# A change to a kernel

A Trainium2 kernel in Tile. Each change is traced through the code before it is run; then its result is given, and at the end why.

## The inputs

From the reference program:

~~~python
D_MODEL = 1024
BATCH = 1
SEQ = 1024
DEPTH = 1
N_MIXERS = 2
EXPAND = 2
D_INNER = EXPAND * D_MODEL
SSD_HEAD_DIM = 64
SSD_HEADS = D_INNER // SSD_HEAD_DIM
SSD_GROUPS = 8
SSD_STATE = 128
SSD_CONV = 5
SSD_CHUNK = 128
CONV_DIM = D_INNER + 2 * SSD_GROUPS * SSD_STATE
SSD_IN = D_INNER + CONV_DIM + 2 * SSD_HEADS
POOL_WINDOWS = (2, 4, 8, 16)
POOL_GROUPS = len(POOL_WINDOWS)
POOL_GROUP_DIM = D_INNER // POOL_GROUPS
POOL_IN = 2 * D_INNER
EPS = 1e-6
DT_MIN = 1e-3
DT_MAX = 1e-1
kernel_name = "bidir_ssd_pool_hybrid"
_drawn_inputs = setup_inputs
def setup_inputs(seed: int = 0) -> dict:
    key = jax.random.key(seed)
    ks = jax.random.split(key, 20)
    n_ssd = len(range(0, DEPTH, N_MIXERS))
    n_pool = DEPTH - n_ssd
    f32 = jnp.float32
    x = jax.random.normal(ks[0], (BATCH, SEQ, D_MODEL), f32)
    norm_w = 1.0 + 0.02 * jax.random.normal(ks[1], (DEPTH, D_MODEL), f32)
    ssd_w_in = jax.random.normal(ks[2], (n_ssd, D_MODEL, SSD_IN), f32) * D_MODEL ** -0.5
    ssd_conv_w = jax.random.normal(ks[3], (n_ssd, SSD_CONV, CONV_DIM), f32) * SSD_CONV ** -0.5
    ssd_conv_b = 0.02 * jax.random.normal(ks[4], (n_ssd, CONV_DIM), f32)
    dt0 = jnp.exp(jax.random.uniform(ks[5], (n_ssd, 2, SSD_HEADS), f32,
                                     math.log(DT_MIN), math.log(DT_MAX)))
    ssd_dt_bias = dt0 + jnp.log(-jnp.expm1(-dt0))
    ssd_a_log = jnp.log(jax.random.uniform(ks[6], (n_ssd, 2, SSD_HEADS), f32, 1.0, 16.0))
    ssd_d = 1.0 + 0.1 * jax.random.normal(ks[7], (n_ssd, SSD_HEADS), f32)
    ssd_norm_w = 1.0 + 0.02 * jax.random.normal(ks[8], (n_ssd, D_INNER), f32)
    ssd_w_out = jax.random.normal(ks[9], (n_ssd, D_INNER, D_MODEL), f32) * D_INNER ** -0.5
    pool_w_in = jax.random.normal(ks[10], (n_pool, D_MODEL, POOL_IN), f32) * D_MODEL ** -0.5
    pool_mix_w = jax.random.normal(ks[11], (n_pool, POOL_GROUPS, POOL_GROUP_DIM, POOL_GROUP_DIM),
                                   f32) * POOL_GROUP_DIM ** -0.5
    pool_scale = 1.0 + 0.1 * jax.random.normal(ks[12], (n_pool, D_INNER), f32)
    pool_w_out = jax.random.normal(ks[13], (n_pool, D_INNER, D_MODEL), f32) * D_INNER ** -0.5
    final_norm_w = 1.0 + 0.02 * jax.random.normal(ks[14], (D_MODEL,), f32)
    return {"x": x, "norm_w": norm_w,
            "ssd_w_in": ssd_w_in, "ssd_conv_w": ssd_conv_w, "ssd_conv_b": ssd_conv_b,
            "ssd_dt_bias": ssd_dt_bias, "ssd_a_log": ssd_a_log, "ssd_d": ssd_d,
            "ssd_norm_w": ssd_norm_w, "ssd_w_out": ssd_w_out,
            "pool_w_in": pool_w_in, "pool_mix_w": pool_mix_w, "pool_scale": pool_scale,
            "pool_w_out": pool_w_out, "final_norm_w": final_norm_w}
def setup_inputs(seed=0):
    import zlib
    import numpy as np
    out = dict(_drawn_inputs(seed))
    spreads = {}
    factors = {}
    for name, (base, spread) in spreads.items():
        noise = np.random.default_rng([zlib.crc32(name.encode()), seed]).standard_normal(out[name].shape)
        drawn = base * np.exp(spread * noise) if base else spread * noise
        out[name] = __import__('jax').numpy.asarray(drawn.astype(out[name].dtype))
    for name, factor in factors.items():
        out[name] = (out[name] * factor).astype(out[name].dtype)
    return out
~~~

## The kernel

This version passes the check below.

~~~python
from contextlib import ExitStack
import concourse.bass as bass
import concourse.tile as tile
from concourse import bass_utils, mybir
from concourse.masks import make_identity
from concourse._compat import with_exitstack
F32 = mybir.dt.float32
R32 = mybir.dt.float32r
U32 = mybir.dt.uint32
AF = mybir.ActivationFunctionType
ALU = mybir.AluOpType
P = 128
L = 1024
DM = 1024
DI = 2048
NK = DM // P
NC = L // P
NG = 8
NH = 32
HG = NH // NG
HD = 64
CW = HG * HD
EPS = 1e-6
X0, B0, C0, DT0 = DI, 2 * DI, 2 * DI + 1024, 2 * DI + 2048
@with_exitstack
def kernel_body(
    ctx: ExitStack,
    tc: tile.TileContext,
    x: bass.AP,
    norm_w: bass.AP,
    w_in: bass.AP,
    conv_w: bass.AP,
    conv_b: bass.AP,
    dt_bias: bass.AP,
    a_log: bass.AP,
    ssd_d: bass.AP,
    ssd_norm_w: bass.AP,
    w_out: bass.AP,
    final_norm_w: bass.AP,
    out: bass.AP,
):
    nc = tc.nc
    PSUM = bass.MemoryType.PSUM
    x = x[0]
    w_in = w_in[0].rearrange("(k p) n -> p k n", p=P)
    w_out = w_out[0].rearrange("(k p) n -> p k n", p=P)
    const = ctx.enter_context(tc.tile_pool(name="const", bufs=1))
    dram = ctx.enter_context(tc.tile_pool(name="dram", bufs=1, space=bass.MemoryType.DRAM))
    ps_ip = ctx.enter_context(tc.tile_pool(name="ps_ip", bufs=2, space=PSUM))
    ps_g = ctx.enter_context(tc.tile_pool(name="ps_g", bufs=4, space=PSUM))
    def pst(name):
        return ps_g.tile([P, 512], F32, tag="g", name=name)
    ident = const.tile([P, P], F32, name="ident")
    make_identity(nc, ident)
    trif = const.tile([P, P], F32, name="trif")
    trib = const.tile([P, P], F32, name="trib")
    ones = const.tile([P, P], F32, name="ones")
    nc.vector.memset(ones, 1.0)
    nc.gpsimd.affine_select(out=trif, in_=ones, compare_op=ALU.is_ge, fill=0.0,
                            base=0, pattern=[[1, P]], channel_multiplier=-1)
    nc.gpsimd.affine_select(out=trib, in_=ones, compare_op=ALU.is_ge, fill=0.0,
                            base=0, pattern=[[-1, P]], channel_multiplier=1)
    neghalf = const.tile([P, 1], F32, name="neghalf")
    nc.vector.memset(neghalf, -0.5)
    fnw = const.tile([P, DM], F32, name="fnw")
    dbc = const.tile([P, NH], F32, name="dbc")
    prm = const.tile([P, 216], F32, name="prm")
    cfb = const.tile([P, 2, NC, NH], F32, name="cfb")
    ecs = const.tile([P, 2, NC, NH], F32, name="ecs")
    wdt = const.tile([P, 2, NC, NH], F32, name="wdt")
    dcy = const.tile([P, 2, NC, NH], F32, name="dcy")
    dtb = const.tile([P, NC, NH], F32, name="dtb")
    rows_d = dram.tile([2 * NC * NH, P], F32, name="rows_d")
    y_d = dram.tile([L, DI], F32, name="y_d")
    def rstd_of(pool, ss, n, eps, name):
        m = pool.tile([P, 1], F32, tag="m1", name=name + "m")
        nc.vector.tensor_scalar(out=m, in0=ss, scalar1=1.0 / n, scalar2=eps,
                                op0=ALU.mult, op1=ALU.add)
        r = pool.tile([P, 1], F32, tag="r1", name=name + "r")
        nc.gpsimd.tensor_tensor(out=r, in0=m, in1=neghalf, op=ALU.pow)
        return r
    main = ExitStack()
    up = main.enter_context(tc.tile_pool(name="up", bufs=1))
    wp = main.enter_context(tc.tile_pool(name="wp", bufs=3))
    cp = main.enter_context(tc.tile_pool(name="cp", bufs=2))
    sp = main.enter_context(tc.tile_pool(name="sp", bufs=2))
    tp = main.enter_context(tc.tile_pool(name="tp", bufs=4))
    uh = up.tile([P, NK, L], R32, name="uh")
    ul = up.tile([P, NK, L], R32, name="ul")
    def load_split(src, kk, n, name):
        raw = wp.tile([P, kk, n], F32, tag="raw", name=name + "r")
        nc.sync.dma_start(out=raw, in_=src)
        hi = wp.tile([P, kk, n], R32, tag="wh", name=name + "h")
        lo = wp.tile([P, kk, n], R32, tag="wl", name=name + "l")
        nc.scalar.copy(hi, raw)
        nc.vector.tensor_tensor(out=lo, in0=raw, in1=hi.bitcast(F32), op=ALU.subtract)
        return hi, lo
    def load_cm(col, name, n=P):
        return load_split(w_in[:, :, col:col + n], NK, n, name)
    def load_z(g):
        return [load_split(w_in[:, 4 * i:4 * i + 4, g * CW:(g + 1) * CW], 4, CW, f"wz{g}_{i}")
                for i in range(2)]
    nwb = cp.tile([P, DM], F32, tag="xc", name="nwb")
    nc.sync.dma_start(out=nwb, in_=norm_w.partition_broadcast(P))
    wz0 = None
    for t in range(NC):
        xt = cp.tile([P, DM], F32, tag="bt", name=f"xt{t}")
        nc.sync.dma_start(out=xt, in_=x[t * P:(t + 1) * P, :])
        if t == 1:
            wz0 = load_z(0)
        sq = cp.tile([P, DM], F32, tag="th", name=f"sq{t}")
        ss = tp.tile([P, 1], F32, tag="ss", name=f"ss{t}")
        nc.scalar.activation(out=sq, in_=xt, func=AF.Square, accum_out=ss)
        r = rstd_of(tp, ss, DM, EPS, f"x{t}")
        u = cp.tile([P, DM], F32, tag="ct", name=f"u{t}")
        nc.vector.scalar_tensor_tensor(out=u, in0=xt, scalar=r, in1=nwb,
                                       op0=ALU.mult, op1=ALU.mult)
        for q in range(2):
            pu = pst(f"pu{t}_{q}")
            for k in range(4):
                nc.tensor.transpose(out=pu[:, k * P:(k + 1) * P],
                                    in_=u[:, (4 * q + k) * P:(4 * q + k + 1) * P],
                                    identity=ident)
            dh = uh[:, 4 * q:4 * q + 4, t * P:(t + 1) * P]
            dl = ul[:, 4 * q:4 * q + 4, t * P:(t + 1) * P]
            pv = pu.rearrange("p (k t) -> p k t", k=4)
            nc.scalar.copy(dh, pv)
            nc.vector.tensor_tensor(out=dl, in0=pv, in1=dh.bitcast(F32), op=ALU.subtract)
    pr = tp.tile([P, 2, P], F32, tag="pr", name="pr", bufs=1)
    cwr = conv_w[0].rearrange("k (t p) -> (k t) p", p=P)
    nc.sync.dma_start(out=pr[:, 0, :], in_=cwr[0:128])
    nc.sync.dma_start(out=pr[0:32, 1, :], in_=cwr[128:160])
    nc.sync.dma_start(out=pr[32:64, 1, :], in_=conv_b[0].rearrange("(t p) -> t p", p=P))
    nc.sync.dma_start(out=pr[64:80, 1, :], in_=ssd_norm_w[0].rearrange("(t p) -> t p", p=P))
    pp = pst("pp")
    nc.tensor.transpose(out=pp[:, 0:128], in_=pr[:, 0, :], identity=ident)
    nc.tensor.transpose(out=pp[:, 128:208], in_=pr[0:80, 1, :], identity=ident[0:80, 0:80])
    nc.vector.tensor_scalar(out=prm[:, 0:192], in0=pp[:, 0:192], scalar1=0.5, scalar2=None,
                            op0=ALU.mult)
    nc.vector.tensor_copy(prm[:, 192:208], pp[:, 192:208])
    nc.sync.dma_start(out=fnw, in_=final_norm_w.rearrange("(o d) -> o d", o=1).partition_broadcast(P))
    nc.sync.dma_start(out=dbc, in_=ssd_d.partition_broadcast(P))
    dtbias = tp.tile([P, 2, NH], F32, tag="dtbias", name="dtbias", bufs=1)
    nc.sync.dma_start(out=dtbias, in_=dt_bias.rearrange("o d h -> o (d h)").partition_broadcast(P))
    abc = tp.tile([P, 2, NH], F32, tag="abc", name="abc", bufs=1)
    nc.sync.dma_start(out=abc, in_=a_log.rearrange("o d h -> o (d h)").partition_broadcast(P))
    gates = {}
    cms = {}
    def z_unit(g, c, wz):
        pz = pst(f"pz{g}_{c}")
        tok = slice(c * P, (c + 1) * P)
        n = 0
        for k in range(NK):
            hi, lo = wz[k // 4]
            for a, b in ((uh, hi), (uh, lo), (ul, hi)):
                nc.tensor.matmul(pz[:, 0:CW], a[:, k, tok], b[:, k % 4, :],
                                 start=n == 0, stop=n == 3 * NK - 1)
                n += 1
        gt = sp.tile([P, CW], F32, tag="gate", name=f"gate{g}_{c}", bufs=10)
        nc.scalar.activation(out=gt, in_=pz[:, 0:CW], func=AF.Tanh, scale=0.5)
        nc.vector.scalar_tensor_tensor(out=gt, in0=gt, scalar=1.0, in1=pz[:, 0:CW],
                                       op0=ALU.add, op1=ALU.mult)
        gates[g, c] = gt
    def cm_matmul(ps, w, m, half):
        hi, lo = w
        tok = slice(half * 512, (half + 1) * 512)
        n = 0
        for k in range(NK):
            for a, b in ((hi, uh), (hi, ul), (lo, uh)):
                nc.tensor.matmul(ps[0:m, tok], a[:, k, :], b[:, k, tok],
                                 start=n == 0, stop=n == 3 * NK - 1)
                n += 1
    def conv(ps, ct, tag, name):
        def w(k):
            return prm[:, k * 32 + ct:k * 32 + ct + 1]
        acc = cp.tile([P, L], F32, tag=tag, name=name)
        nc.scalar.activation(out=acc, in_=ps, func=AF.Identity, scale=w(2),
                             bias=prm[:, 160 + ct:161 + ct])
        for k in (0, 1, 3, 4):
            s = k - 2
            o = slice(max(0, -s), L - max(0, s))
            i = slice(max(0, s), L - max(0, -s))
            nc.vector.scalar_tensor_tensor(out=acc[:, o], in0=ps[:, i], scalar=w(k),
                                           in1=acc[:, o], op0=ALU.mult, op1=ALU.add)
        th = cp.tile([P, L], F32, tag="th", name=name + "t")
        nc.scalar.activation(out=th, in_=acc, func=AF.Tanh)
        nc.vector.scalar_tensor_tensor(out=acc, in0=th, scalar=1.0, in1=acc,
                                       op0=ALU.add, op1=ALU.mult)
        return acc
    def z_units(g, wz=None):
        if wz is None:
            wz = load_z(g)
        for c in range(NC):
            z_unit(g, c, wz)
            yield
    def cm_units(g, names):
        cols = {"x0": (X0 + g * CW, 2 * g, "xc"), "x1": (X0 + g * CW + P, 2 * g + 1, "xc"),
                "B": (B0 + g * P, 16 + g, "bt"), "C": (C0 + g * P, 24 + g, "ct")}
        for nm in names:
            col, ct, tag = cols[nm]
            w = load_cm(col, f"w{nm}{g}")
            ps = ps_ip.tile([P, L], F32, tag="ip", name=f"ip{nm}{g}")
            cm_matmul(ps, w, P, 0)
            yield
            cm_matmul(ps, w, P, 1)
            cms[g, nm] = conv(ps, ct, tag, f"{nm}_{g}")
            yield
    for _ in z_units(0, wz0):
        pass
    wd = load_cm(DT0, "wdt", 2 * NH)
    psd = ps_ip.tile([P, L], F32, tag="ip", name="psd")
    cm_matmul(psd, wd, 2 * NH, 0)
    cm_matmul(psd, wd, 2 * NH, 1)
    dsb = cp.tile([2 * NH, L], F32, tag="th", name="dsb")
    nc.scalar.copy(dsb, psd[0:2 * NH, :])
    pv = pst("pv")
    for c in range(NC):
        nc.tensor.transpose(out=pv[:, c * 64:(c + 1) * 64], in_=dsb[:, c * P:(c + 1) * P],
                            identity=ident[0:64, 0:64])
    def sm(name, tag):
        return cp.tile([P, 2, NC, NH], F32, tag=tag, name=name)
    FULL = [P, 2, NC, NH]
    v = sm("v", "bt")
    nc.vector.tensor_tensor(out=v, in0=pv.rearrange("p (c d h) -> p d c h", c=NC, d=2),
                            in1=dtbias.unsqueeze(2).broadcast_to(FULL), op=ALU.add)
    e = sm("e", "ct")
    nc.scalar.activation(out=e, in_=v, func=AF.Abs)
    nc.scalar.activation(out=e, in_=e, func=AF.Exp, scale=-1.0)
    s_ = sm("s_", "th")
    nc.vector.tensor_scalar(out=s_, in0=e, scalar1=2.0, scalar2=None, op0=ALU.add)
    nc.vector.reciprocal(out=s_, in_=s_)
    nc.vector.tensor_tensor(out=s_, in0=s_, in1=e, op=ALU.mult)
    q_ = sm("q_", "xc")
    nc.vector.tensor_tensor(out=q_, in0=s_, in1=s_, op=ALU.mult)
    nc.vector.tensor_scalar(out=e, in0=q_, scalar1=1.0 / 17, scalar2=None, op0=ALU.mult)
    for k in range(7, 0, -1):
        nc.vector.scalar_tensor_tensor(out=e, in0=e, scalar=1.0 / (2 * k + 1), in1=q_,
                                       op0=ALU.add, op1=ALU.mult)
    nc.vector.scalar_tensor_tensor(out=e, in0=e, scalar=1.0, in1=s_, op0=ALU.add, op1=ALU.mult)
    nc.vector.tensor_scalar(out=s_, in0=v, scalar1=0.0, scalar2=None, op0=ALU.max)
    dt = sm("dt", "xc")
    nc.vector.scalar_tensor_tensor(out=dt, in0=e, scalar=2.0, in1=s_, op0=ALU.mult, op1=ALU.add)
    nc.vector.tensor_copy(dtb, dt[:, 1])
    far = sm("far", "th")
    nc.vector.tensor_scalar(out=far, in0=v, scalar1=-18.0, scalar2=None, op0=ALU.is_lt)
    nc.vector.tensor_scalar(out=e, in0=dt, scalar1=1e-12, scalar2=None, op0=ALU.max)
    nc.scalar.activation(out=e, in_=e, func=AF.Ln)
    nc.vector.copy_predicated(e, far.bitcast(U32), v)
    nc.scalar.activation(out=abc, in_=abc, func=AF.Exp)
    nc.vector.tensor_scalar(out=abc, in0=abc, scalar1=-1.0, scalar2=None, op0=ALU.mult)
    nc.vector.tensor_tensor(out=dt, in0=dt, in1=abc.unsqueeze(2).broadcast_to(FULL), op=ALU.mult)
    pa = pst("pa")
    pt = pst("pt")
    nc.tensor.matmul(pa[:, 0:256], trif, dt[:, 0], start=True, stop=True)
    nc.tensor.matmul(pa[:, 256:512], trib, dt[:, 1], start=True, stop=True)
    nc.tensor.matmul(pt, ones, dt, start=True, stop=True)
    acs = sm("acs", "bt")
    flat = "p d c h -> p (d c h)"
    acsf = acs.rearrange(flat)
    nc.vector.tensor_copy(acsf, pa)
    nc.scalar.activation(out=ecs.rearrange(flat), in_=pa, func=AF.Exp)
    nc.scalar.activation(out=dcy.rearrange(flat), in_=pt, func=AF.Exp)
    nc.vector.tensor_tensor(out=cfb, in0=e, in1=acs, op=ALU.subtract)
    nc.vector.tensor_tensor(out=wdt.rearrange(flat), in0=pt, in1=cfb.rearrange(flat), op=ALU.add)
    nc.scalar.activation(out=wdt, in_=wdt, func=AF.Exp)
    par = pst("par")
    for b in range(4):
        nc.tensor.transpose(out=par[:, b * P:(b + 1) * P], in_=acsf[:, b * P:(b + 1) * P],
                            identity=ident)
    rws = cp.tile([P, 4, P], F32, tag="th", name="rws")
    nc.vector.tensor_copy(rws.rearrange("p b l -> p (b l)"), par)
    nc.sync.dma_start(out=rows_d.rearrange("(b p) l -> p b l", p=P), in_=rws)
    rows_v = rows_d.rearrange("(d c h) l -> d c h l", d=2, c=NC)
    def bc4(ap, n):
        return ap.unsqueeze(2).broadcast_to([P, HG, n])
    def h4(ap):
        return ap.rearrange("p (h q) -> p h q", h=HG)
    def hsl(g, h):
        return slice(g * HG + h, g * HG + h + 1)
    def update(g, d, c, prev, ps, name):
        tag, bufs = ("pf", 2) if d == 0 else ("pb", 9)
        st = sp.tile([P, CW], F32, tag=tag, name=name, bufs=bufs)
        if prev is None:
            nc.scalar.copy(st, ps[:, 0:CW])
        else:
            for h in range(HG):
                cs = slice(h * HD, (h + 1) * HD)
                nc.vector.scalar_tensor_tensor(out=st[:, cs], in0=prev[:, cs],
                                               scalar=dcy[:, d, c, hsl(g, h)], in1=ps[:, cs],
                                               op0=ALU.mult, op1=ALU.add)
        return st
    def state(g, d, c, xb, name):
        xw = sp.tile([P, CW], F32, tag="xw", name="xw" + name, bufs=2)
        nc.vector.tensor_tensor(out=h4(xw), in0=h4(xb[:, 0:CW]),
                                in1=bc4(wdt[:, d, c, g * HG:(g + 1) * HG], HD), op=ALU.mult)
        ps = pst("s" + name)
        nc.tensor.matmul(ps[:, 0:CW], xb[:, CW:CW + P], xw, start=True, stop=True)
        return ps
    def ssd_units(g):
        xbs, pbs = {}, {NC - 1: None}
        x0, x1, bt, ct = (cms.pop((g, n)) for n in ("x0", "x1", "B", "C"))
        for c in range(NC - 1, -1, -1):
            tok = slice(c * P, (c + 1) * P)
            pxb = pst(f"pxb{g}_{c}")
            for i, src in enumerate((x0, x1, bt)):
                nc.tensor.transpose(out=pxb[:, i * P:(i + 1) * P], in_=src[:, tok], identity=ident)
            xb = sp.tile([P, 3 * P], F32, tag="xb", name=f"xb{g}_{c}", bufs=12)
            nc.scalar.copy(xb, pxb[:, 0:3 * P])
            xbs[c] = xb
            if c > 0:
                ps = state(g, 1, c, xb, f"b{g}_{c}")
                pbs[c - 1] = update(g, 1, c, pbs[c], ps, f"pb{g}_{c - 1}")
            yield
        pf = None
        for c in range(NC):
            tok = slice(c * P, (c + 1) * P)
            xb = xbs.pop(c)
            fb = sp.tile([P, 2, HG, P], F32, tag="fb", name=f"fb{g}_{c}")
            for d in range(2):
                src = rows_v[d, c, g * HG:(g + 1) * HG, :].rearrange("h l -> (h l)")
                nc.sync.dma_start(out=fb[:, d].rearrange("p h l -> p (h l)"),
                                  in_=src.unsqueeze(0).partition_broadcast(P))
            for d in range(2):
                for h in range(HG):
                    nc.scalar.activation(out=fb[:, d, h], in_=fb[:, d, h], func=AF.Identity,
                                         bias=cfb[:, d, c, hsl(g, h)])
            nc.vector.copy_predicated(fb[:, 1], trif.bitcast(U32).unsqueeze(1).broadcast_to([P, HG, P]),
                                      fb[:, 0])
            ef = fb[:, 1]
            nc.scalar.activation(out=ef, in_=ef, func=AF.Exp)
            pcb = pst(f"pcb{g}_{c}")
            nc.tensor.matmul(pcb[:, 0:P], bt[:, tok], ct[:, tok], start=True, stop=True)
            mt = sp.tile([P, HG, P], F32, tag="mt", name=f"mt{g}_{c}")
            nc.vector.tensor_tensor(out=mt, in0=ef,
                                    in1=pcb[:, 0:P].unsqueeze(1).broadcast_to([P, HG, P]),
                                    op=ALU.mult)
            cbd = tp.tile([P, 1], F32, tag="cbd", name=f"cbd{g}_{c}")
            junk = sp.tile([P, CW], F32, tag="junk", name=f"junk{g}_{c}")
            nc.vector.scalar_tensor_tensor(out=junk[:, 0:P], in0=pcb[:, 0:P], scalar=1.0, in1=ident,
                                           op0=ALU.mult, op1=ALU.mult, accum_out=cbd)
            coef = tp.tile([P, HG], F32, tag="coef", name=f"coef{g}_{c}")
            nc.vector.scalar_tensor_tensor(out=coef, in0=dtb[:, c, g * HG:(g + 1) * HG], scalar=cbd,
                                           in1=dbc[:, g * HG:(g + 1) * HG],
                                           op0=ALU.mult, op1=ALU.add)
            pyo = None
            if pf is not None or pbs[c] is not None:
                pyo = pst(f"pyo{g}_{c}")
                for d, st in ((0, pf), (1, pbs[c])):
                    if st is not None:
                        nc.tensor.matmul(pyo[:, d * CW:(d + 1) * CW], ct[:, tok], st,
                                         start=True, stop=True)
            pyd = pst(f"pyd{g}_{c}")
            y = sp.tile([P, CW], F32, tag="y", name=f"y{g}_{c}")
            for h in range(HG):
                cs = slice(h * HD, (h + 1) * HD)
                nc.tensor.matmul(pyd[:, cs], mt[:, h, :], xb[:, cs], start=True, stop=True)
            for h in range(HG):
                cs = slice(h * HD, (h + 1) * HD)
                nc.vector.scalar_tensor_tensor(out=y[:, cs], in0=xb[:, cs], scalar=coef[:, h:h + 1],
                                               in1=pyd[:, cs], op0=ALU.mult, op1=ALU.add)
            for d, st in ((0, pf), (1, pbs[c])):
                if st is None:
                    continue
                for h in range(HG):
                    cs = slice(h * HD, (h + 1) * HD)
                    nc.vector.scalar_tensor_tensor(
                        out=y[:, cs], in0=pyo[:, d * CW + h * HD:d * CW + (h + 1) * HD],
                        scalar=ecs[:, d, c, hsl(g, h)], in1=y[:, cs], op0=ALU.mult, op1=ALU.add)
            if c < NC - 1:
                ps = state(g, 0, c, xb, f"f{g}_{c}")
                pf = update(g, 0, c, pf, ps, f"pf{g}_{c}")
            nc.vector.tensor_tensor(out=y, in0=y, in1=gates.pop((g, c)), op=ALU.mult)
            ss = tp.tile([P, 1], F32, tag="ss", name=f"ys{g}_{c}")
            nc.scalar.activation(out=junk, in_=y, func=AF.Square, accum_out=ss)
            r = rstd_of(tp, ss, CW, 4 * EPS, f"y{g}_{c}")
            nc.scalar.activation(out=y, in_=y, func=AF.Copy, scale=r)
            nc.sync.dma_start(out=y_d[tok, g * CW:(g + 1) * CW], in_=y)
            yield
    for _ in cm_units(0, ("B", "C", "x0", "x1")):
        pass
    for g in range(NG):
        work = ssd_units(g)
        last = g + 1 == NG
        bc = iter(()) if last else cm_units(g + 1, ("B", "C"))
        xx = iter(()) if last else cm_units(g + 1, ("x0", "x1"))
        zz = iter(()) if last else z_units(g + 1)
        for i in range(2 * NC):
            next(work)
            if i >= NC:
                next(zz, None)
            if i % 2 == 1:
                next(bc if i < NC else xx, None)
        next(work, None)
    main.close()
    with ExitStack() as es:
        op = es.enter_context(tc.tile_pool(name="op", bufs=1))
        rp = es.enter_context(tc.tile_pool(name="rp", bufs=2))
        NO = DI // P
        woh = op.tile([P, NO, DM], R32, name="woh")
        wol = op.tile([P, NO, DM], R32, name="wol")
        for k in range(NO):
            raw = rp.tile([P, DM], F32, tag="raw", name=f"wo{k}")
            nc.sync.dma_start(out=raw, in_=w_out[:, k, :])
            sc = prm[:, 192 + k:193 + k]
            nc.scalar.activation(out=woh[:, k, :], in_=raw, func=AF.Copy, scale=sc)
            nc.vector.scalar_tensor_tensor(out=wol[:, k, :], in0=raw, scalar=sc,
                                           in1=woh[:, k, :].bitcast(F32),
                                           op0=ALU.mult, op1=ALU.subtract)
        for t in range(NC):
            tok = slice(t * P, (t + 1) * P)
            yt = rp.tile([P, DI], F32, tag="yt", name=f"yt{t}")
            nc.sync.dma_start(out=yt, in_=y_d[tok, :])
            xt = rp.tile([P, DM], F32, tag="xt", name=f"xr{t}")
            nc.sync.dma_start(out=xt, in_=x[tok, :])
            yh = rp.tile([P, NO, P], R32, tag="yh", name=f"yh{t}", bufs=1)
            yl = rp.tile([P, NO, P], R32, tag="yl", name=f"yl{t}", bufs=1)
            po = ps_ip.tile([P, DM], F32, tag="ip", name=f"po{t}")
            for q in range(4):
                py = pst(f"py{t}_{q}")
                for k in range(4):
                    nc.tensor.transpose(out=py[:, k * P:(k + 1) * P],
                                        in_=yt[:, (4 * q + k) * P:(4 * q + k + 1) * P],
                                        identity=ident)
                pv_ = py.rearrange("p (k t) -> p k t", k=4)
                dh = yh[:, 4 * q:4 * q + 4, :]
                nc.scalar.copy(dh, pv_)
                nc.vector.tensor_tensor(out=yl[:, 4 * q:4 * q + 4, :], in0=pv_,
                                        in1=dh.bitcast(F32), op=ALU.subtract)
            n = 0
            for k in range(NO):
                for a, b in ((yh, woh), (yh, wol), (yl, woh)):
                    for hf in range(2):
                        cs = slice(hf * 512, (hf + 1) * 512)
                        nc.tensor.matmul(po[:, cs], a[:, k, :], b[:, k, cs],
                                         start=n == 0, stop=n == 3 * NO - 1)
                    n += 1
            nc.vector.tensor_tensor(out=xt, in0=po, in1=xt, op=ALU.add)
            sq = rp.tile([P, DM], F32, tag="sq", name=f"osq{t}", bufs=1)
            ss = tpo = rp.tile([P, 1], F32, tag="oss", name=f"oss{t}")
            nc.scalar.activation(out=sq, in_=xt, func=AF.Square, accum_out=ss)
            r = rstd_of(rp, ss, DM, EPS, f"o{t}")
            nc.vector.scalar_tensor_tensor(out=xt, in0=xt, scalar=r, in1=fnw,
                                           op0=ALU.mult, op1=ALU.mult)
            nc.sync.dma_start(out=out[tok, :], in_=xt)
_INS = ["x", "norm_w", "ssd_w_in", "ssd_conv_w", "ssd_conv_b", "ssd_dt_bias", "ssd_a_log", "ssd_d",
        "ssd_norm_w", "ssd_w_out", "final_norm_w"]
_OUTS = [((1024, 1024), "float32")]
def kernel(**inputs):
    import numpy as _np
    import concourse.bacc as _bacc
    import concourse.tile as _tile
    from concourse import mybir as _mybir
    from concourse.bass_utils import run_bass_kernel_spmd as _run
    nc = _bacc.Bacc("TRN2", target_bir_lowering=False, num_devices=1)
    arrays, args = {}, []
    for name in _INS:
        a = _np.ascontiguousarray(inputs[name])
        arrays[f"in_{name}_dram"] = a
        args.append(nc.dram_tensor(f"in_{name}_dram", a.shape, _mybir.dt.from_np(a.dtype),
                                   kind="ExternalInput").ap())
    for i, (shape, dtype) in enumerate(_OUTS):
        dt = _mybir.dt.from_np(_np.dtype(dtype))
        args.append(nc.dram_tensor(f"out_{i}_dram", shape, dt, kind="ExternalOutput").ap())
    with _tile.TileContext(nc) as tc:
        kernel_body(tc, *args)
    r = _run(nc, [arrays], core_ids=[0])
    got = r.results[0]["out_0_dram"]
    return got.reshape(1, 1024, 1024)
~~~

## The check

Each version is built for the chip and then run in the instruction-level simulator with its race detector on. The run must end, and the outputs must be finite and agree with the reference within bounds. A version can fail by a data race, a semaphore race, a deadlock, NaN or inf, wrong values, a read of memory that it has not written, or a refusal by the build. The simulator fills memory that was never written with NaN and refuses most reads of bytes that still belong to an earlier tile. Tile gives a tile its slot at its first write; tiles of one tag take their slots in the order in which the code first writes them, while other ready work may be reordered; a deadlock over slots is found when the kernel is built.

## Change 1, to the kernel above

~~~diff
--- before.py
+++ after.py
@@ -100,7 +100,7 @@
     def load_z(g):
         return [load_split(w_in[:, 4 * i:4 * i + 4, g * CW:(g + 1) * CW], 4, CW, f"wz{g}_{i}")
                 for i in range(2)]
-    nwb = cp.tile([P, DM], F32, tag="xc", name="nwb")
+    nwb = cp.tile([P, DM], F32, tag="xc", name="nwb", bufs=3)
     nc.sync.dma_start(out=nwb, in_=norm_w.partition_broadcast(P))
     wz0 = None
     for t in range(NC):
@@ -173,7 +173,7 @@
     def conv(ps, ct, tag, name):
         def w(k):
             return prm[:, k * 32 + ct:k * 32 + ct + 1]
-        acc = cp.tile([P, L], F32, tag=tag, name=name)
+        acc = cp.tile([P, L], F32, tag=tag, name=name, bufs=3 if tag == "xc" else 2)
         nc.scalar.activation(out=acc, in_=ps, func=AF.Identity, scale=w(2),
                              bias=prm[:, 160 + ct:161 + ct])
         for k in (0, 1, 3, 4):
@@ -218,7 +218,7 @@
         nc.tensor.transpose(out=pv[:, c * 64:(c + 1) * 64], in_=dsb[:, c * P:(c + 1) * P],
                             identity=ident[0:64, 0:64])
     def sm(name, tag):
-        return cp.tile([P, 2, NC, NH], F32, tag=tag, name=name)
+        return cp.tile([P, 2, NC, NH], F32, tag=tag, name=name, bufs=3 if tag == "xc" else 2)
     FULL = [P, 2, NC, NH]
     v = sm("v", "bt")
     nc.vector.tensor_tensor(out=v, in0=pv.rearrange("p (c d h) -> p d c h", c=NC, d=2),
@@ -262,6 +262,7 @@
     nc.scalar.activation(out=dcy.rearrange(flat), in_=pt, func=AF.Exp)
     nc.vector.tensor_tensor(out=cfb, in0=e, in1=acs, op=ALU.subtract)
     nc.vector.tensor_tensor(out=wdt.rearrange(flat), in0=pt, in1=cfb.rearrange(flat), op=ALU.add)
+    nc.vector.tensor_tensor(out=cfb[:, 1], in0=cfb[:, 1], in1=cfb[:, 0], op=ALU.subtract)
     nc.scalar.activation(out=wdt, in_=wdt, func=AF.Exp)
     par = pst("par")
     for b in range(4):
@@ -283,11 +284,9 @@
         if prev is None:
             nc.scalar.copy(st, ps[:, 0:CW])
         else:
-            for h in range(HG):
-                cs = slice(h * HD, (h + 1) * HD)
-                nc.vector.scalar_tensor_tensor(out=st[:, cs], in0=prev[:, cs],
-                                               scalar=dcy[:, d, c, hsl(g, h)], in1=ps[:, cs],
-                                               op0=ALU.mult, op1=ALU.add)
+            nc.vector.tensor_tensor(out=h4(st), in0=h4(prev),
+                                    in1=bc4(dcy[:, d, c, g * HG:(g + 1) * HG], HD), op=ALU.mult)
+            nc.vector.tensor_tensor(out=st, in0=st, in1=ps[:, 0:CW], op=ALU.add)
         return st
     def state(g, d, c, xb, name):
         xw = sp.tile([P, CW], F32, tag="xw", name="xw" + name, bufs=2)
@@ -320,14 +319,15 @@
                 src = rows_v[d, c, g * HG:(g + 1) * HG, :].rearrange("h l -> (h l)")
                 nc.sync.dma_start(out=fb[:, d].rearrange("p h l -> p (h l)"),
                                   in_=src.unsqueeze(0).partition_broadcast(P))
-            for d in range(2):
-                for h in range(HG):
-                    nc.scalar.activation(out=fb[:, d, h], in_=fb[:, d, h], func=AF.Identity,
-                                         bias=cfb[:, d, c, hsl(g, h)])
-            nc.vector.copy_predicated(fb[:, 1], trif.bitcast(U32).unsqueeze(1).broadcast_to([P, HG, P]),
+            ef = fb[:, 1]
+            for h in range(HG):
+                nc.scalar.activation(out=ef[:, h], in_=ef[:, h], func=AF.Identity,
+                                     bias=cfb[:, 1, c, hsl(g, h)])
+            nc.vector.copy_predicated(ef, trif.bitcast(U32).unsqueeze(1).broadcast_to([P, HG, P]),
                                       fb[:, 0])
-            ef = fb[:, 1]
-            nc.scalar.activation(out=ef, in_=ef, func=AF.Exp)
+            for h in range(HG):
+                nc.scalar.activation(out=ef[:, h], in_=ef[:, h], func=AF.Exp,
+                                     bias=cfb[:, 0, c, hsl(g, h)])
             pcb = pst(f"pcb{g}_{c}")
             nc.tensor.matmul(pcb[:, 0:P], bt[:, tok], ct[:, tok], start=True, stop=True)
             mt = sp.tile([P, HG, P], F32, tag="mt", name=f"mt{g}_{c}")
@@ -361,11 +361,12 @@
             for d, st in ((0, pf), (1, pbs[c])):
                 if st is None:
                     continue
+                yo = sp.tile([P, CW], F32, tag="yo", name=f"yo{d}{g}_{c}")
                 for h in range(HG):
                     cs = slice(h * HD, (h + 1) * HD)
-                    nc.vector.scalar_tensor_tensor(
-                        out=y[:, cs], in0=pyo[:, d * CW + h * HD:d * CW + (h + 1) * HD],
-                        scalar=ecs[:, d, c, hsl(g, h)], in1=y[:, cs], op0=ALU.mult, op1=ALU.add)
+                    nc.scalar.activation(out=yo[:, cs], in_=pyo[:, d * CW + h * HD:d * CW + (h + 1) * HD],
+                                         func=AF.Copy, scale=ecs[:, d, c, hsl(g, h)])
+                nc.vector.tensor_tensor(out=y, in0=y, in1=yo, op=ALU.add)
             if c < NC - 1:
                 ps = state(g, 0, c, xb, f"f{g}_{c}")
                 pf = update(g, 0, c, pf, ps, f"pf{g}_{c}")
@@ -381,16 +382,21 @@
     for g in range(NG):
         work = ssd_units(g)
         last = g + 1 == NG
-        bc = iter(()) if last else cm_units(g + 1, ("B", "C"))
-        xx = iter(()) if last else cm_units(g + 1, ("x0", "x1"))
+        early = iter(()) if last else cm_units(g + 1, ("B", "C", "x0"))
+        late = iter(()) if last else cm_units(g + 1, ("x1",))
         zz = iter(()) if last else z_units(g + 1)
         for i in range(2 * NC):
             next(work)
-            if i >= NC:
+            if i < NC:
+                if i % 4:
+                    next(early, None)
+            else:
                 next(zz, None)
-            if i % 2 == 1:
-                next(bc if i < NC else xx, None)
-        next(work, None)
+                if i % 4 == 1:
+                    next(late, None)
+        for it in (work, early, late, zz):
+            for _ in it:
+                pass
     main.close()
     with ExitStack() as es:
         op = es.enter_context(tc.tile_pool(name="op", bufs=1))
~~~

### Trace

1. Hunks in order.
 - `nwb`: tag "xc" in `cp` gets `bufs=3`.
 - `conv`: `acc` gets 3 slots for "xc", 2 for "bt" and "ct".
 - `sm`: the same rule, so `q_` and `dt` use 3 slots.
 - After `wdt` is formed, `cfb[:, 1]` becomes `cfb[:, 1] - cfb[:, 0]`.
 - `update`: four fused ops become a multiply and an add over 256 columns.
 - Decay tile: four biases fewer; the second bias moves into the Exp.
 - New tag "yo" in `sp`, [P, 256] F32, default 2 slots; ScalarE scales `pyo` and VectorE adds.
 - Driver: `early` (B, C, x0), `late` (x1), and a drain of all generators.

2. Decay algebra. Let a = `cfb[:,0]` and b = `cfb[:,1]` before the change. After the subtraction the second slot holds b - a. Where `trif` is zero the tile holds row1 + b - a, and the Exp adds a, giving row1 + b as before. Where `trif` is set, `copy_predicated` puts in raw row0, and the Exp adds a, giving row0 + a. Both match the old values up to rounding.

3. Does `wdt` still see the old b? The line `in0=pt, in1=cfb.rearrange(flat)` is written before the in-place subtraction, on the same tile. Tile orders the later write after that read and the `bias=` reads after the write. The old contents reach `wdt`.

4. `update`: `h4(st)` is [P, 4, 64], and `bc4(dcy[:, d, c, g*4:(g+1)*4], HD)` broadcasts [P, 4] to [P, 4, 64]. The product is prev times decay, and `ps[:, 0:CW]` is then added. The second op has one PSUM input, and its output repeats an input exactly, element for element. `st` is fully written before it is read.

5. `yo`: four ScalarE copies write columns 0:64, 64:128, 128:192 and 192:256, so every column is written before the add. The source `pyo` columns d*256 onward are written by the matmul for that same d; `if st is None: continue` skips a missing side. ScalarE may read PSUM, and a [P, 1] scale is a legal operand. Two slots, one per direction, are freed by the add.

6. Driver counts. For i = 0..7, `i % 4` is nonzero at 1, 2, 3, 5, 6, 7: six steps, exactly B, C and x0 at two units each. For i = 8..15, `i % 4 == 1` holds at 9 and 13: two steps for x1. `zz` takes eight. The final loop finds every generator exhausted in effect, so `cms` has all four tiles before the next group pops them.

7. Can the xc slots block? In order: nwb, q_, dt, x0(0), x1(0), x0(1), x1(1). While group 0 runs, x0 and x1 hold two slots, and x0(1) takes the third at i = 6 or 7. Group 0's transposes read x0 and x1 only in the first eight units, so x1(1), convolved at i = 13, finds a released slot. For "bt" and "ct" the next group's tile is the second of two, as before. `z_units` starts at i = 8 after `gates.pop` in the same unit, so at most eight gates are live within ten slots. No cycle appears.

8. Space: the diff grows `cp` by one 4096-byte slot and `sp` by 2 × 1024 bytes. Does the total still fit? Per partition, with [P, 1] tiles padded to 32 bytes:
 - `const`: four 512-byte matrices 2048, `neghalf` 32, `fnw` 4096, `dbc` 128, `prm` 864, four 2048-byte tables 8192, `dtb` 1024; sum 16384.
 - `up`: `uh` and `ul` at 8 × 1024 × 4 = 32768 each; 65536.
 - `wp`: raw, wh, wl at 4096 each, 3 slots; 36864.
 - `cp`: xc 3, bt 2, th 2, ct 2, nine slots of 4096; 36864 (32768 before).
 - `sp`: gate 10240, pf 2048, pb 9216, xw 2048, xb 12 × 1536 = 18432, fb 8192, mt 4096, junk 2048, y 2048, yo 2048; 60416 (58368 before).
 - `tp`: ss, m1, r1, cbd, coef at 4 × 32 each, 640; pr 1024, dtbias 256, abc 256; 2176.

9. The sum is 16384 + 65536 + 36864 + 36864 + 60416 + 2176 = 218240 bytes. The Trainium skill's SBUF page gives 224 KiB active per partition, less a 16 KiB descriptor scratch, so about 208 KiB = 212992 bytes usable. The version before needs 218240 - 6144 = 212096 bytes, which fits with 896 to spare. The new one is 5248 bytes over. Leaving out the padding of the small tiles saves only about 600 bytes, far less than the excess.

10. Could the pools not coexist? `up`, `wp`, `cp`, `sp` and `tp` are all entered on `main`, which closes only at `main.close()` after the group loop; `const` lives throughout. `op` and `rp` open later and do not add to this sum. No tag or slot count was reduced in exchange. PSUM is unchanged: `ps_ip` 2 × 2 banks plus `ps_g` 4 banks makes 8.

11. Weighing: the arithmetic, ordering and slot rotation all close. The space sum does not: six KiB are added to a layout with under one KiB free. That is met at the build, on every schedule, before any instruction runs. The remaining doubt is the exact usable limit, given as approximate. The forecast is a refusal by the build for lack of SBUF.

Verdict before the run: the build refuses it (chance of passing: 8 in 100).

### Result

The version was refused by the build.

~~~text
ValueError: Not enough space for pool "sp" with 59 kb per partition, max_allocated=0 in MemoryType.SB. There was 55.84375 kb per partition left
  Pool allocated at kernel.py:86
  line 471, in kernel: kernel_body(tc, *args)
~~~

## Trying a fix

Steps 8 and 9 found it. The message's 59 kb is the 60416 bytes of `sp`; 55.84375 kb is 57184, short by 3232 before the 2176 of `tp`. Eight `xb` tiles live per group, so trimming twelve slots to eight returns 6144 and keeps both new buffers.

~~~diff
--- before.py
+++ after.py
@@ -304,5 +304,5 @@
             for i, src in enumerate((x0, x1, bt)):
                 nc.tensor.transpose(out=pxb[:, i * P:(i + 1) * P], in_=src[:, tok], identity=ident)
-            xb = sp.tile([P, 3 * P], F32, tag="xb", name=f"xb{g}_{c}", bufs=12)
+            xb = sp.tile([P, 3 * P], F32, tag="xb", name=f"xb{g}_{c}", bufs=8)
             nc.scalar.copy(xb, pxb[:, 0:3 * P])
             xbs[c] = xb
~~~

`sp` falls to 54272 bytes, leaving 2912 for the 2176 of `tp`; the five pools and `const` total what the passing version used. The new risk is slot waiting: eight `xb` tiles must live together, and the next group's first copy needs a release. Every reader of the old group is written earlier, so no cycle is expected. A hidden fault in the unrun arithmetic remains a small risk. Chance of passing: 92 in 100.

The patched version passed the check.

The run confirms that returning 6144 bytes lets every pool fit and that the rest of the change passes the check; it was not run on a chip. The patch cures the fault for the check: memory is really freed, and both new buffers stay. It gives up the four spare "xb" slots through which the next group's copies could run ahead. "gate" at 10 and "pb" at 9 also have slots to spare.

## Why change 1 failed

The rule is the trace's own: pools open at the same time share one partition's space, and a pool is refused when its tags times their slots exceed what the earlier pools left. Before the change the layout fitted with 736 bytes free, which was its only protection. By the same sums, either addition alone, the third "xc" slot or the two "yo" slots, would be refused (not run).

On a chip. The build refuses this version, so no program exists and nothing reaches a chip.

The trace in hindsight. Steps 8 to 10 decided it. Step 1's "four biases fewer" holds only for the Identity activations: the four Exps now carry a bias each, so eight biases remain. Step 7 is loose: "x0(1) takes the third at i = 6 or 7" is only i = 7, since `early` reaches the x0 `conv` on its sixth step. Step 9's "saves only about 600 bytes" recounts to 540.

Step 9's limit of 212992 is the skill page's approximate figure. The message implies 155648 + 57184 = 212832, so "5248 bytes over" becomes 5408 with `tp`, and "896 to spare" becomes 736. The first result settles the doubt in step 11 about the limit. The pass of the patched version bears out the judgement in step 11 that arithmetic, ordering and slot rotation close, with "xb" at eight slots.

To carry over. When a change adds slots, a new tag or a larger tile, add up in bytes every pool open at the same time, in the order they are opened, including the ones opened after it. Pools open at the same time that leave under 1 KiB free cannot take even a two-slot [128, 256] float32 tag with bytes of its own unless space is given back among them.
